# A change to a kernel

A Trainium2 kernel in Tile for eight cores. Each change is traced through the code before it is run; then its result is given, and at the end why.

## The inputs

From the reference program:

~~~python
D_MODEL = 2048
BATCH = 1
SEQ = 256
DEPTH = 2
PLE_DIM = 256
N_EVEN = (DEPTH + 1) // 2
N_ODD = DEPTH // 2
CHUNK = 64
CONV_W = 4
EPS = 1e-6
A_DK = 128
A_WIDTH = D_MODEL // 2
A_HEADS = A_WIDTH // A_DK
A_DV = A_WIDTH // A_HEADS
A_QK = A_HEADS * A_DK
B_WIDTH = D_MODEL // 2
B_BLOCK = 128
B_BLOCKS = B_WIDTH // B_BLOCK
LRU_C = 8.0
C_DK = 128
C_DV = 256
C_WIDTH = D_MODEL
C_HEADS = C_WIDTH // C_DV
C_QK = C_HEADS * C_DK
EVEN_IN = 2 * A_QK + 2 * A_WIDTH + 2 * B_WIDTH
EVEN_MIX = A_WIDTH + B_WIDTH
ODD_IN = 2 * C_QK + 3 * C_WIDTH + 2 * C_HEADS
ODD_MIX = C_WIDTH
kernel_name = "hybrid_hgrn2_rglru_mlstm_trunk"
~~~

The reference program's inputs, by name, type and shape, before any split over the cores:

~~~text
x: bfloat16 [1, 256, 2048]
p: bfloat16 [2, 1, 256, 256]
e_norm: bfloat16 [1, 2048]
e_w_in: bfloat16 [1, 2048, 6144]
a_lb_logits: bfloat16 [2, 1024]
a_norm: bfloat16 [1, 1024]
b_conv_w: bfloat16 [1, 4, 1024]
b_conv_b: bfloat16 [1, 1024]
b_w_r: bfloat16 [1, 8, 128, 128]
b_b_r: bfloat16 [1, 1024]
b_w_i: bfloat16 [1, 8, 128, 128]
b_b_i: bfloat16 [1, 1024]
b_lambda: bfloat16 [1, 1024]
e_w_out: bfloat16 [1, 2048, 2048]
o_norm: bfloat16 [1, 2048]
o_w_in: bfloat16 [1, 2048, 8208]
c_conv_w: bfloat16 [1, 4, 2048]
c_conv_b: bfloat16 [1, 2048]
c_b_i: bfloat16 [1, 8]
c_b_f: bfloat16 [1, 8]
c_norm: bfloat16 [1, 2048]
o_w_out: bfloat16 [1, 2048, 2048]
ple_w: bfloat16 [2, 256, 2048]
ple_norm: bfloat16 [2, 2048]
ple_gate_w: bfloat16 [2, 2048, 2048]
final_norm: bfloat16 [2048]
~~~

## The kernel

This version passes the check below. Parts that the changes do not touch are left out, as marked.

~~~python
import math
import numpy as np
import ml_dtypes
import concourse.bass as bass
from concourse import mybir
from concourse.libnrt import PhysicalAddress, get_dma_mask_from_physical
BF = mybir.dt.bfloat16
F32 = mybir.dt.float32
F16 = mybir.dt.float16
AF = mybir.ActivationFunctionType
OP = mybir.AluOpType
EPS = 1e-6
GRP = [list(range(8))]
def input_shard_spec():
    a = ("core_a", "core_b", "hbm")
    b = ("hbm", "core_a", "core_b")
    return {
        "x": (None, None, "hbm"),
        "e_norm": (None, "hbm"),
        "e_w_in": (None, "hbm", None),
        "a_lb_logits": (None, a),
        "a_norm": (None, a),
# ... lines 23 to 39 left out
    }
def _consts():
    bf = ml_dtypes.bfloat16
    i = np.arange(128)
    ident = np.eye(128, dtype=np.float32)
    s, t = i[:, None], i[None, :]
    masks = [s == t]
    for n in (1, 2, 4, 8, 16, 32, 64):
        masks.append((s // (2 * n) == t // (2 * n)) & ((s // n) % 2 == 0) & ((t // n) % 2 == 1))
    masks = np.stack(masks, 1).astype(bf)
    upper = (s <= t).astype(np.float32)
    cb = np.concatenate([masks.reshape(128, 1024), upper.astype(bf), np.where(s <= t, 0.0, 1e30).astype(bf)], 1)
    return ident.astype(bf), cb
def kernel(tc, ins, outs):
# ... lines 54 to 61 left out
    V, S, G, T = nc.vector, nc.scalar, nc.gpsimd, nc.tensor
    par_v = pidv % 2
    oth_a = (pida + 1) % 2
    pair = pid // 2
    SYNC = mybir.DependencyInfo(mybir.DependencyClass.Sync, mybir.DependencyReason.DATA)
# ... lines 67 to 70 left out
    ):
        cnt = [0]
        phase = {}
        def sb(shape, dt=F32, name=None, keep=False, tag=None):
            cnt[0] += 1
            nm = f"{name or 't'}_{cnt[0]}"
            if tag:
                return ap.tile(shape, dt, name=nm, tag=tag)
            if keep:
                return ap.tile(shape, dt, name=nm)
            size = math.prod(shape[1:]) * (4 if dt == F32 else 2)
            size = -(-size // 256) * 256
            j = phase.get(size, 0)
            phase[size] = j + 1
            return ap.tile(shape, dt, name=nm, tag=f"s{size}_{j}")
        def psum(bank, dt=F32):
            cnt[0] += 1
            return pp.tile([128, 512 if dt == F32 else 1024], dt, name=f"ps_{cnt[0]}", tag=f"b{bank}")
        def mm(o, l, r, st, sp):
            return T.matmul(o, l, r, start=st, stop=sp, skip_group_check=True)
        loads = []
        def load(dst, src, parts=1):
            n = dst.shape[1] // parts
            for i in range(parts):
                sl = slice(i * n, (i + 1) * n)
                d = nc.sync.dma_start(out=dst[:, sl], in_=src[:, sl])
                if len(loads) >= DEPTH:
                    tc.add_manual_dep(d.ins, loads[-DEPTH].ins.name, SYNC, reason="few loads ahead of an exchange")
                loads.append(d)
        def table(name):
            S.preload_act_table_set(name)
        DEPTH = 3
        LNEXP, TANH = "natural_log_exp_and_others", "exp_and_others"
        bR = lambda r: (r % 2) * 4 + r // 2
        ident = wp.tile([128, 128], BF, name="ident")
        nc.scalar.dma_start(out=ident[:], in_=ident_d[:, :])
        xn = wp.tile([128, 2, 1024], BF, name="xn", tag="xn")
        for h in range(2):
            nc.sync.dma_start(out=xn[:, h, :], in_=ins["x"][0, h * 128:(h + 1) * 128, :])
        rr = lambda n: n.rearrange("o (r c) -> (o r) c", c=128)
        rows_a = wp.tile([8, 128], BF, name="rows_a")
        rows_b = wp.tile([11, 128], BF, name="rows_b")
        rows_c = wp.tile([16, 128], BF, name="rows_c")
# ... lines 114 to 121 left out
        rowt = wp.tile([1, 514], BF, name="rowt")
        ew = ins["e_w_in"][0].rearrange("(k p) c -> p k c", p=128)
        we = {}
        masks = wp.tile([128, 10, 128], BF, name="masks")
        wri = wp.tile([128, 2, 128], BF, name="wri")
        for nm, gi in (("f", 1), ("q", 0), ("xb", 4), ("i", 2), ("za", 3), ("zb", 5)):
            wi = len(we)
            if wi % 2 == 0:
                wpair = wp.tile([128, 2, 8, 256], BF, name=f"we_{wi}", tag=f"wr{wi // 2}")
# ... lines 131 to 137 left out
        xc_nat = wp.tile([128, 2, 256], BF, name="xc_nat")
        ple = wp.tile([128, 2, 2, 2, 256], BF, name="ple", tag="xn")
# ... lines 140 to 143 left out
        weo = wp.tile([128, 16, 256], BF, name="weo", tag="weo")
# ... lines 145 to 161 left out
        wg = [wp.tile([128, 16, 256], BF, name="wg0")]
        load(wg[0][:], kp(ins["ple_gate_w"][0]), 4)
        ow = kp(ins["o_w_in"][0])
        wkq = wp.tile([128, 16, 256], BF, name="wkq")
        load(wkq[:], ow[:, :, bass.ds(par * 1024 + pair * 256, 256)], 4)
        wv = wp.tile([128, 16, 272], BF, name="wv")
        wog = wp.tile([128, 16, 256], BF, name="wog")
        wz = wp.tile([128, 16, 256], BF, name="wz", tag="wr0")
        woo = wp.tile([128, 16, 256], BF, name="woo", tag="wr1")
        wg.append(wp.tile([128, 16, 256], BF, name="wg1", tag="wr2"))
# ... lines 172 to 177 left out
        ev_x = wp.tile([128, 2], F32, name="ev_x")
        ev_u = {nm: wp.tile([128, 256], F16, name=f"ev_u{nm}") for nm in we}
        ev_kq = wp.tile([128, 259], F16, name="ev_kq")
        ev_y = [wp.tile([128, 8, 2, 128], F16, name=f"ev_y{h}") for h in range(2)]
        ev_h1 = [wp.tile([128, 8, 2, 128], BF, name=f"ev_h1{h}") for h in range(2)]
        ev_h2 = [wp.tile([128, 8, 2, 128], BF, name=f"ev_h2{h}") for h in range(2)]
        ev_y2 = [wp.tile([128, 8, 2, 128], F16, name=f"ev_y2{h}") for h in range(2)]
        ev_h3 = [wp.tile([128, 8, 2, 128], BF, name=f"ev_h3{h}") for h in range(2)]
        ev_f = [wp.tile([128, 8, 258], BF, name=f"ev_f{h}") for h in range(2)]
        ev_ple = wp.tile([8, 512], F32, name="ev_ple")
        ev_ss = wp.tile([8, 256], F32, name="ev_ss")
# ... lines 189 to 195 left out
        slot = {r.name: cc.sems[i] for i, r in enumerate(recvs)}
        def gather(dst, src, pat):
            sem = slot[dst.name]
            inc = cc.remote_dma_broadcast_einops(dst[:], src, remote_sem=sem, repeat=pat)
            cc.wait_inc(sem, inc, acquire=[dst[:]])
        def swap(buf, dst, src):
            sem = slot[buf.name]
            for arm in tc.SwitchCoreId([mybir.EngineType.Pool], n=128):
                me = arm.pa.phys
                pa = PhysicalAddress.from_phys(me ^ 1)
                mask = get_dma_mask_from_physical(me, me ^ 1)
                cc.remote_dma(dst, src, remote_sem=sem, pid=pa.pnc, routing_id=pa.rid, dma_engine_mask=mask)
            cc.wait_inc(sem, bin(mask).count("1"), acquire=[buf[:]])
        table(LNEXP)
        ones_w = wp.tile([128, 512], BF, name="ones_w")
        V.memset(ones_w[:], 1.0)
        ones_bf = ones_w[:, 0:128]
        def warm(n, bank):
            t = psum(bank)
            for _ in range(n):
                mm(t[:], ones_bf, ones_w[:], True, True)
        ones_f = wp.tile([128, 128], F32, name="ones_f")
        V.memset(ones_f[:], 1.0)
        def const_col(val, p=128):
            t = wp.tile([p, 1], F32, name=f"cc{cnt[0]}")
            cnt[0] += 1
            V.memset(t[:], val)
            return t
# ... lines 224 to 228 left out
        lna_c = const_col(2.0 * lnalpha + math.log(EPS))
        ssx = sb([128, 2], F32, "ssx")
        hT = sb([128, 8, 256], F16, "hT")
        sqk = hT[:].rearrange("p k t -> p (k t)")[:, 0:1024]
        sqj = hT[:].rearrange("p k t -> p (k t)")[:, 1024:2048]
        identf = wp.tile([128, 128], F32, name="identf")
        enc = wp.tile([128, 8], F32, name="enc")
        V.tensor_copy(identf[:], ident[:])
        V.tensor_tensor_reduce(sqk, xn[:, 0, :], xn[:, 0, :], 1.0, 0.0, OP.mult, OP.add, ssx[:, 0:1])
        S.activation(sqj, xn[:, 1, :], AF.Square, accum_out=ssx[:, 1:2])
        swap(ev_x, ev_x[:], ssx[:])
        warm(8, 0)
        tps = []
        for h in range(2):
            tp = psum(5 + h, BF)
            for j in range(8):
                T.transpose(tp[:, j * 128:(j + 1) * 128], xn[:, h, j * 128:(j + 1) * 128], ident[:])
            tps.append(tp)
            if h == 0:
                pca = psum(4, BF)
                T.transpose(pca[:, 0:8], rows_a[:, :], ident[0:8, 0:8])
                V.tensor_scalar(out=enc[:], in0=pca[:, 0:8], scalar1=1.0 / 16, scalar2=None, op0=OP.mult)
        warm(4, 0)
        for h in range(2):
            V.tensor_tensor(
                out=hT[:, :, h * 128:(h + 1) * 128], in0=tps[h][:].rearrange("p (k t) -> p k t", k=8),
                in1=enc[:].unsqueeze(2).to_broadcast([128, 8, 128]), op=OP.mult)
        rsx = sb([128, 2], F32, "rsx")
        V.tensor_add(rsx[:], ssx[:], ev_x[:])
        S.activation(rsx[:], rsx[:], AF.Ln, scale=1.0 / 2048, bias=eps_c[:])
        S.activation(rsx[:], rsx[:], AF.Exp, scale=-0.5, bias=ln16_c[:])
        drs = sb([128, 2, 128], F32, "drs")
        for h in range(2):
            V.tensor_scalar(out=drs[:, h, :], in0=identf[:], scalar1=rsx[:, h:h + 1], scalar2=None, op0=OP.mult)
        def s1_mm(nm, p, a):
            for k in range(8):
                mm(p[:, a * 256:(a + 1) * 256], we[nm][:, k, a * 128:(a + 1) * 128], hT[:, k, :], k == 0, k == 7)
        def s1_send(nm, p):
            snd = sb([128, 256], F16, "snd")
            S.activation(snd[:], p[:, bass.ds(oth_a * 256, 256)], AF.Copy)
            swap(ev_u[nm], ev_u[nm][:], snd[:])
        def s1_sum(nm, p, out, tmp=None):
            us = out if tmp is None else tmp
            V.tensor_add(us, p[:, bass.ds(par_v * 256, 256)], ev_u[nm][:])
            V.tensor_mul(out, us, rsxb[:])
        f_ps = psum(0)
# ... lines 275 to 284 left out
        pcol = wp.tile([128, 11], F32, name="pcol")
        V.tensor_copy(pcol[:], pcb[:, 0:11])
        col = lambda i: pcol[:, i:i + 1]
        prm = wp.tile([128, 16], F32, name="prm")
# ... lines 289 to 294 left out
        V.tensor_scalar(out=prm[:, 8:9], in0=col(10), scalar1=-1.0, scalar2=0.0, op0=OP.mult, op1=OP.max)
        V.tensor_scalar(out=prm[:, 11:13], in0=pcol[:, 8:10], scalar1=0.5, scalar2=None, op0=OP.mult)
        V.tensor_scalar(out=prm[:, 13:14], in0=col(2), scalar1=0.5, scalar2=None, op0=OP.mult)
        hb_r, hb_i, anh = prm[:, 11:12], prm[:, 12:13], prm[:, 13:14]
        def mkdiag(cols, base, nm):
            d = wp.tile([128, 4, 128], BF, name=f"diag_{nm}")
            for j in range(4):
                V.tensor_scalar(out=d[:, j, :], in0=ident[:], scalar1=cols[:, base + j:base + j + 1], scalar2=None, op0=OP.mult)
            return d
        diag_b = mkdiag(pcol, 3, "b")
        V.tensor_add(prm[:, 8:9], prm[:, 8:9], prm[:, 7:8])
        V.tensor_scalar(out=prm[:, 9:10], in0=prm[:, 8:9], scalar1=4.0, scalar2=None, op0=OP.mult)
        V.tensor_scalar(out=prm[:, 10:11], in0=prm[:, 8:9], scalar1=-4.0, scalar2=None, op0=OP.mult)
        sp4, nsp4 = prm[:, 9:10], prm[:, 10:11]
        xbp = sb([128, 259], F16, "xbp")
        V.memset(xbp[:, 0:3], 0.0)
        q_ps = psum(1)
        s1_mm("q", q_ps, 0)
        s1_mm("q", q_ps, 1)
        s1_send("q", q_ps)
        uf = sb([128, 256], F32, "uf")
        s1_sum("f", f_ps, uf[:])
        thf = sb([128, 256], F32, "thf", tag="thA")
        S.activation(thf[:], uf[:], AF.Tanh, scale=0.5)
        V.tensor_scalar(out=prm[:, 2:3], in0=prm[:, 1:2], scalar1=-0.25, scalar2=0.25, op0=OP.mult, op1=OP.add)
        V.tensor_scalar(out=prm[:, 3:4], in0=prm[:, 1:2], scalar1=0.25, scalar2=0.75, op0=OP.mult, op1=OP.add)
        V.tensor_scalar(out=prm[:, 4:5], in0=prm[:, 1:2], scalar1=0.25, scalar2=-0.25, op0=OP.mult, op1=OP.add)
        c1, c0, nc1 = prm[:, 2:3], prm[:, 3:4], prm[:, 4:5]
        x_ps = psum(2)
        s1_mm("xb", x_ps, 0)
        s1_mm("xb", x_ps, 1)
        s1_send("xb", x_ps)
        F = [sb([128, 256], F32, "fg")]
        V.tensor_scalar(out=F[0][:], in0=thf[:], scalar1=c1, scalar2=c0, op0=OP.mult, op1=OP.add)
        K = [sb([128, 256], F16, "K0")]
        V.tensor_scalar(out=K[0][:], in0=thf[:], scalar1=nc1, scalar2=c1, op0=OP.mult, op1=OP.add)
        uq = sb([128, 256], F32, "uq")
        s1_sum("q", q_ps, uq[:])
        thq = sb([128, 256], F32, "thq", tag="thB")
        S.activation(thq[:], uq[:], AF.Tanh, scale=0.5)
        def view(t, n):
            return t[:].rearrange("p (b two n) -> p b two n", two=2, n=n)
        def halves(i):
            n = 1 << i
            Fv = F[i][:].rearrange("p (b two) -> p b two", two=2)
            nb = 128 // n
            return n, nb, Fv, Fv[:, :, 0:1].to_broadcast([128, nb, n]), Fv[:, :, 1:2].to_broadcast([128, nb, n])
        def k_level(i):
            n, nb, Fv, bq, bk = halves(i)
            K.append(sb([128, 256], F16, "K"))
            S.activation(view(K[-1], n)[:, :, 1, :], view(K[i], n)[:, :, 1, :], AF.Copy)
            V.tensor_mul(view(K[-1], n)[:, :, 0, :], view(K[i], n)[:, :, 0, :], bk)
            F.append(sb([128, nb], F32, "F2"))
            V.tensor_mul(F[-1][:].unsqueeze(2), Fv[:, :, 0:1], Fv[:, :, 1:2])
        def q_level(i):
            n, nb, Fv, bq, bk = halves(i)
            Q.append(sb([128, 256], F16, "Q"))
            S.activation(view(Q[-1], n)[:, :, 0, :], view(Q[i], n)[:, :, 0, :], AF.Copy)
            V.tensor_mul(view(Q[-1], n)[:, :, 1, :], view(Q[i], n)[:, :, 1, :], bq)
        def score(l, q):
            for h in range(2):
                hs = slice(h * 128, (h + 1) * 128)
                mm(at_ps[h, l // 4][:, (l % 4) * 128:(l % 4 + 1) * 128], K[max(l - 1, 0)][:, hs], q[:, hs], True, True)
        k_level(0)
        Q0 = sb([128, 256], F16, "Q0")
        V.scalar_tensor_tensor(out=Q0[:], in0=thq[:], scalar=1.0, in1=uq[:], op0=OP.add, op1=OP.mult)
        Q = [sb([128, 256], F16, "Q1")]
        V.tensor_mul(Q[0][:], Q0[:], F[0][:])
        at_ps = {(h, b): psum(4 + 2 * h + b) for h in range(2) for b in range(2)}
        v_ps = psum(3)
        v3 = v_ps[:].rearrange("p (h f) -> p h f", h=2)
        for h in range(2):
            for k in range(8):
                mm(v_ps[:, h * 256:(h + 1) * 256], hT[:, k, h * 128:(h + 1) * 128], we["i"][:, k, :], k == 0, k == 7)
        k_level(1)
        q_level(0)
        sndv = sb([128, 2, 128], F16, "snd")
        S.activation(sndv[:], v3[:, :, bass.ds(oth_a * 128, 128)], AF.Copy)
        swap(ev_u["i"], ev_u["i"][:], sndv[:].rearrange("p h f -> p (h f)"))
        s1_sum("xb", x_ps, xbp[:, 3:259], sb([128, 256], F32, "uxb")[:])
        k_level(2)
        q_level(1)
        za_ps = psum(0)
        s1_mm("za", za_ps, 0)
        score(0, Q0)
        score(1, Q[0])
        cv_ps = psum(2)
        for j in range(4):
            mm(cv_ps[:, 0:256], diag_b[:, j, :], xbp[:, j:j + 256], j == 0, j == 3)
        xc = sb([128, 256], F16, "xc")
        S.activation(xc[:], cv_ps[:, 0:256], AF.Identity, bias=col(7))
        s1_mm("za", za_ps, 1)
        s1_send("za", za_ps)
        k_level(3)
        q_level(2)
        score(2, Q[1])
        score(3, Q[2])
        zb_ps = psum(1)
        s1_mm("zb", zb_ps, 0)
        mm(cv_ps[:, 256:512], wri[:, 0, :], xc[:], True, True)
        mm(cv_ps[:, 0:256], wri[:, 1, :], xc[:], True, True)
        thr = sb([128, 256], F32, "thr")
        S.activation(thr[:], cv_ps[:, 256:512], AF.Tanh, scale=0.5, bias=hb_r)
        k_level(4)
        q_level(3)
        thi = sb([128, 256], F32, "thi")
        S.activation(thi[:], cv_ps[:, 0:256], AF.Tanh, scale=0.5, bias=hb_i)
        k_level(5)
        q_level(4)
        aa = sb([128, 256], F32, "aa")
        S.activation(aa[:], thr[:], AF.Exp, scale=nsp4, bias=nsp4)
        vs = sb([128, 2, 128], F32, "vs")
        V.tensor_add(vs[:], v3[:, :, bass.ds(par_v * 128, 128)], ev_u["i"][:].rearrange("p (h f) -> p h f", h=2))
        v_bf = sb([128, 2, 128], F16, "v_bf")
        for h in range(2):
            V.tensor_scalar(out=v_bf[:, h, :], in0=vs[:, h, :], scalar1=rsx[:, h:h + 1], scalar2=None, op0=OP.mult)
        score(4, Q[3])
        score(5, Q[4])
        s1_mm("zb", zb_ps, 1)
        s1_send("zb", zb_ps)
        thc = sb([128, 256], F32, "thc")
        S.activation(thc[:], thr[:], AF.Tanh, scale=sp4, bias=sp4)
        k_level(6)
        q_level(5)
        q_level(6)
        a2 = sb([128, 256], F32, "a2")
        S.activation(a2[:], aa[:], AF.Square)
        score(6, Q[5])
        score(7, Q[6])
        am = {}
        def masked(h, b):
            am[h, b] = sb([128, 4, 128], F16, "am")
            V.tensor_mul(am[h, b][:], at_ps[h, b][:].rearrange("p (l t) -> p l t", l=4), masks[:, 4 * b:4 * b + 4, :])
        uza = sb([128, 256], F32, "uza")
        s1_sum("za", za_ps, uza[:])
        thza = sb([128, 256], F32, "thza", tag="thA")
        S.activation(thza[:], uza[:], AF.Tanh, scale=0.5)
        table(LNEXP)
        masked(0, 0)
        mu = thc
        V.scalar_tensor_tensor(out=mu[:], in0=a2[:], scalar=1.0, in1=thc[:], op0=OP.add, op1=OP.mult)
        V.tensor_scalar(out=mu[:], in0=mu[:], scalar1=1e-18, scalar2=None, op0=OP.max)
        S.activation(mu[:], mu[:], AF.Ln)
        S.activation(mu[:], mu[:], AF.Exp, scale=0.5, bias=lnh_c[:])
        masked(1, 0)
        masked(0, 1)
        masked(1, 1)
        o_ps = psum(3)
        mm(o_ps[:, 256:384], K[7][:, 0:128], Q[7][:, 128:256], True, True)
        ax = sb([128, 128], F16, "ax")
        S.activation(ax[:], o_ps[:, 256:384], AF.Copy)
        for h in range(2):
            hs = slice(h * 128, (h + 1) * 128)
            for l in range(8):
                mm(o_ps[:, hs], v_bf[:, h, :], am[h, l // 4][:, l % 4, :], l == 0, (h == 0 and l == 7))
            if h == 1:
                mm(o_ps[:, hs], v_bf[:, 0, :], ax[:], False, True)
        gx = sb([128, 256], F32, "gx")
        V.scalar_tensor_tensor(out=gx[:], in0=thi[:], scalar=1.0, in1=xc[:], op0=OP.add, op1=OP.mult)
        V.tensor_mul(gx[:], gx[:], mu[:])
        hh = sb([128, 256], F32, "hh")
        V.tensor_tensor_scan(hh[:], aa[:], gx[:], 0.0, OP.mult, OP.add)
        gza = sb([128, 256], F32, "gza")
        V.scalar_tensor_tensor(out=gza[:], in0=thza[:], scalar=1.0, in1=uza[:], op0=OP.add, op1=OP.mult)
        uzb = sb([128, 256], F32, "uzb")
        s1_sum("zb", zb_ps, uzb[:])
        szb = sb([128, 256], F32, "szb", tag="thB")
        V.tensor_scalar(out=szb[:], in0=uzb[:], scalar1=-80.0, scalar2=None, op0=OP.max)
        S.activation(szb[:], szb[:], AF.Exp, scale=-1.0)
        S.activation(szb[:], szb[:], AF.Ln, bias=1.0)
        S.activation(szb[:], szb[:], AF.Exp, scale=-1.0)
        sqo = sb([128, 256], BF, "sqo")
        ms_ps = psum(0)
        rso = sb([128, 256], F32, "rso")
        S.activation(sqo[:], o_ps[:, 0:256], AF.Square)
        mm(ms_ps[:, 0:256], ones_bf, sqo[:], True, True)
        S.activation(rso[:], ms_ps[:, 0:256], AF.Ln, scale=1.0 / 128, bias=eps4_c[:])
        S.activation(rso[:], rso[:], AF.Exp, scale=-0.5)
        V.tensor_mul(hh[:], hh[:], uzb[:])
        V.tensor_mul(gza[:], o_ps[:, 0:256], gza[:])
        ysend = [sb([128, 2, 128], F16, "ysend") for _ in range(2)]
# ... lines 476 to 483 left out
        pc2 = wp.tile([128, 16], F32, name="pc2")
# ... lines 485 to 487 left out
        rbc = wp.tile([128, 514], F32, name="rbc")
# ... lines 489 to 492 left out
        pn1_b, fn_b, cbi, cbf = rbc[:, 0:256], rbc[:, 256:512], rbc[:, 512:513], rbc[:, 513:514]
        prm2 = wp.tile([128, 8], F32, name="prm2")
        V.tensor_scalar(out=prm2[:, 0:2], in0=pc2[:, 4:6], scalar1=0.5, scalar2=None, op0=OP.mult)
        V.tensor_scalar(out=prm2[:, 2:4], in0=pc2[:, 2:4], scalar1=0.5, scalar2=None, op0=OP.mult)
        V.tensor_scalar(out=prm2[:, 4:6], in0=pc2[:, 14:16], scalar1=0.5, scalar2=None, op0=OP.mult)
        onorm = pc2[:, 0:2].unsqueeze(2).to_broadcast([128, 2, 128])
        xT = sb([128, 2, 2, 128], F32, "xT", keep=True)
# ... lines 500 to 513 left out
        pl = [sb([128, 2, 256], F32, "pl", keep=True) for _ in range(2)]
        ssrow = sb([1, 512], F32, "ssrow")
        for d in range(2):
# ... lines 517 to 526 left out
            if d == 0:
                S.activation(sq[:], pl[d][:], AF.Square)
                for a in range(2):
                    mm(r_p[0:1, 0:256], ones_w[:, 0:1], sq[:, a, :], a == 0, a == 1)
            else:
                sc = sb([128, 2], F32, "sc")
                for a in range(2):
                    S.activation(sq[:, a, :], pl[d][:, a, :], AF.Square, accum_out=sc[:, a:a + 1])
                    mm(r_p[0:1, a * 128:(a + 1) * 128], sc[:, a:a + 1], identf[:], True, True)
            V.tensor_copy(ssrow[:, d * 256:(d + 1) * 256], r_p[0:1, 0:256])
        gather(ev_ple, ssrow[:], "R p f -> S (R p) f")
        rs_p = psum(5)
        mm(rs_p[:, 0:256], ones_f[0:8, :], ev_ple[:, 0:256], True, True)
        rs0 = sb([128, 256], F32, "rs0")
        S.activation(rs0[:], rs_p[:, 0:256], AF.Ln, scale=1.0 / 2048, bias=eps_c[:])
        S.activation(rs0[:], rs0[:], AF.Exp, scale=-0.5)
        rs_c = psum(6)
        for h in range(2):
            mm(rs_c[:, h:h + 1], ev_ple[:, 256 + h * 128:256 + (h + 1) * 128], ones_f[0:8, 0:1], True, True)
        rs1 = sb([128, 2], F32, "rs1", keep=True)
        S.activation(rs1[:], rs_c[:, 0:2], AF.Ln, scale=1.0 / 2048, bias=eps_c[:])
        S.activation(rs1[:], rs1[:], AF.Exp, scale=-0.5)
        table(TANH)
        plg = sb([128, 2, 256], F32, "plg")
        for a in range(2):
            V.scalar_tensor_tensor(out=pl[0][:, a, :], in0=pl[0][:, a, :], scalar=prm2[:, a:a + 1], in1=rs0[:], op0=OP.mult, op1=OP.mult)
            V.tensor_scalar(out=plg[:, a, :], in0=pl[0][:, a, :], scalar1=pc2[:, a:a + 1], scalar2=None, op0=OP.mult)
        h1 = [sb([128, 2, 128], F32, "h1", keep=True) for _ in range(2)]
        h1g = [sb([128, 2, 128], F32, "h1g") for _ in range(2)]
        h1b = [sb([128, 2, 128], BF, "h1b") for _ in range(2)]
        for h in range(2):
            p = psum(h)
            for c in range(2):
                for k in range(16):
                    mm(p[:, c * 128:(c + 1) * 128], weo[:, k, c * 128:(c + 1) * 128], ev_y[h][:, k % 8, k // 8, :], k == 0, k == 15)
            p3 = p[:, 0:256].rearrange("p (c t) -> p c t", c=2)
            V.tensor_add(h1b[h][:], p3, xT[:, :, h, :])
            gather(ev_h1[h], h1b[h][:], "R p a t -> S p R a t")
            V.tensor_add(h1[h][:], p3, xT[:, :, h, :])
            V.tensor_tensor(out=h1g[h][:], in0=h1[h][:], in1=onorm, op=OP.mult)
        diag_k = {0: mkdiag(pc2, 6, "own"), 1: mkdiag(pc2, 10, "recv")}
        for a in range(2):
            V.tensor_scalar(out=pl[1][:, a, :], in0=pl[1][:, a, :], scalar1=rs1[:, a:a + 1], scalar2=0.5, op0=OP.mult, op1=OP.mult)
            V.tensor_mul(pl[1][:, a, :], pl[1][:, a, :], pn1_b)
        h2 = [sb([128, 2, 128], F32, "h2", keep=True) for _ in range(2)]
        h2b = [sb([128, 2, 128], BF, "h2b") for _ in range(2)]
        ss2_p = psum(4)
        for h in range(2):
            hs = slice(h * 128, (h + 1) * 128)
            p = psum(2 + h)
            for c in range(2):
                for k in range(16):
                    mm(p[:, c * 128:(c + 1) * 128], wg[0][:, 2 * bR(k // 2) + k % 2, c * 128:(c + 1) * 128], ev_h1[h][:, k // 2, k % 2, :], k == 0, k == 15)
            th = sb([128, 2, 128], F32, "thg")
            S.activation(th[:], p[:, 0:256].rearrange("p (c t) -> p c t", c=2), AF.Tanh, scale=0.5)
            tg = sb([128, 2, 128], F32, "tg")
            V.scalar_tensor_tensor(out=tg[:], in0=th[:], scalar=1.0, in1=plg[:, :, hs], op0=OP.add, op1=OP.mult)
            V.tensor_add(h2b[h][:], tg[:], h1g[h][:])
            gather(ev_h2[h], h2b[h][:], "R p a t -> S p R a t")
            V.scalar_tensor_tensor(out=h2[h][:], in0=th[:], scalar=1.0, in1=pl[0][:, :, hs], op0=OP.add, op1=OP.mult)
            V.tensor_add(h2[h][:], h2[h][:], h1[h][:])
            sq = sb([128, 2, 128], BF, "sq2")
            S.activation(sq[:], h2[h][:], AF.Square)
            for c in range(2):
                mm(ss2_p[0:1, hs], ones_w[:, 0:1], sq[:, c, :], c == 0, c == 1)
        ss2 = sb([1, 256], F32, "ss2")
        V.tensor_copy(ss2[:], ss2_p[0:1, 0:256])
        table(LNEXP)
        gather(ev_ss, ss2[:], "R p f -> S (R p) f")
        phase.clear()
        kt = [(r, a, 2 * bR(r) + a) for r in range(8) for a in range(2)]
        def s4(w, c0_, c1_, o, h):
            for i, (r, a, k) in enumerate(kt):
                mm(o, w[:, k, c0_:c1_], ev_h2[h][:, r, a, :], i == 0, i == 15)
        kq_ps = psum(0)
        for h in range(2):
            for a in range(2):
                s4(wkq, a * 128, (a + 1) * 128, kq_ps[:, a * 256 + h * 128:a * 256 + (h + 1) * 128], h)
        rsb_p = psum(5)
        mm(rsb_p[:, 0:256], ones_f[0:8, :], ev_ss[:, :], True, True)
        for h in range(2):
            mm(rsb_p[:, 256 + h:257 + h], ev_ss[:, h * 128:(h + 1) * 128], ones_f[0:8, 0:1], True, True)
        rsb = sb([128, 258], F32, "rsb", keep=True)
        S.activation(rsb[:], rsb_p[:, 0:258], AF.Ln, scale=1.0 / 2048, bias=eps_c[:])
        S.activation(rsb[:], rsb[:], AF.Exp, scale=-0.5)
        rsc = lambda h: rsb[:, 256 + h:257 + h]
        kqs = sb([128, 256], F16, "kqs")
# ... lines 614 to 627 left out
        kq = sb([128, 512], F16, "kq")
        def conv(s, src):
            for j in range(4):
                mm(kqc_ps[:, s * 256:(s + 1) * 256], diag_k[s][:, j, :], src[:, j:j + 256], j == 0, j == 3)
        def conv_out(s):
            t1 = sb([128, 256], F32, "t1")
            S.activation(t1[:], kqc_ps[:, s * 256:(s + 1) * 256], AF.Tanh, scale=0.5, bias=prm2[:, 4 + s:5 + s])
            t2 = sb([128, 256], F32, "t2")
            V.tensor_scalar(out=t2[:], in0=kqc_ps[:, s * 256:(s + 1) * 256], scalar1=pc2[:, 14 + s:15 + s], scalar2=None, op0=OP.add)
            dst = oth_v if s == 0 else par_v
            V.scalar_tensor_tensor(out=kq[:, bass.ds(dst * 256, 256)], in0=t1[:], scalar=1.0, in1=t2[:], op0=OP.add, op1=OP.mult)
# ... lines 639 to 654 left out
        V.tensor_scalar(out=gcol[:, 1, :], in0=gcol[:, 1, :], scalar1=0.0, scalar2=None, op0=OP.min)
# ... lines 656 to 685 left out
        V.scalar_tensor_tensor(out=w0[:, 0:128], in0=M_r[:, 0:128], scalar=acol[:, 0:1], in1=mb, op0=OP.subtract, op1=OP.max)
        V.tensor_scalar(out=w0[:, 128:256], in0=M_r[:, 128:256], scalar1=acol[:, 0:1], scalar2=0.0, op0=OP.subtract, op1=OP.max)
        V.scalar_tensor_tensor(out=w1[:], in0=M_r[:, 128:256], scalar=acol[:, 1:2], in1=mb, op0=OP.subtract, op1=OP.max)
# ... lines 689 to 702 left out
        V.tensor_scalar(out=m_r[:], in0=m_r[:], scalar1=-24.0, scalar2=None, op0=OP.max)
# ... lines 704 to 707 left out
        V.tensor_tensor(out=os_[:], in0=og_ps[:].rearrange("p (a t) -> p a t", a=2), in1=rsb2, op=OP.mult)
# ... lines 709 to 729 left out
        D = sb([128, 256], F32, "D")
# ... lines 731 to 733 left out
        gg = sb([128, 2, 256], F32, "gg")
        def z_in(h):
            hs = slice(h * 128, (h + 1) * 128)
            V.tensor_tensor(out=zs[:, :, hs], in0=z3[:, :, hs], in1=rsb[:, hs].unsqueeze(1).to_broadcast([128, 2, 128]), op=OP.mult)
            V.tensor_scalar(out=sz[:, :, hs], in0=zs[:, :, hs], scalar1=-80.0, scalar2=None, op0=OP.max)
        def z_sig(h):
            hs = slice(h * 128, (h + 1) * 128)
            S.activation(sz[:, :, hs], sz[:, :, hs], AF.Exp, scale=-1.0)
            S.activation(sz[:, :, hs], sz[:, :, hs], AF.Ln, bias=1.0)
            S.activation(sz[:, :, hs], sz[:, :, hs], AF.Exp, scale=-1.0)
        z_in(0)
        V.tensor_tensor(out=gg[:], in0=n3, in1=os_[:], op=OP.mult)
# ... lines 746 to 750 left out
        y2s = [sb([128, 2, 128], F16, "y2s") for _ in range(2)]
        def y_out(h):
            hs = slice(h * 128, (h + 1) * 128)
            V.tensor_mul(gg[:, :, hs], gg[:, :, hs], zs[:, :, hs])
            V.tensor_tensor(out=gg[:, :, hs], in0=gg[:, :, hs], in1=D[:, hs].unsqueeze(1).to_broadcast([128, 2, 128]), op=OP.mult)
            V.tensor_mul(y2s[h][:], gg[:, :, hs], sz[:, :, hs])
            gather(ev_y2[h], y2s[h][:], "R p a t -> S p R a t")
# ... lines 758 to 760 left out
        y_out(1)
        table(TANH)
        warm(10, 0)
        phase.clear()
        h3 = [sb([128, 2, 128], F32, "h3", keep=True) for _ in range(2)]
        h3b = [sb([128, 2, 128], BF, "h3b") for _ in range(2)]
        h3n = [sb([128, 256], F32, "h3n", keep=True) for _ in range(2)]
        for h in range(2):
            p = psum(h)
            for c in range(2):
                for k in range(16):
                    mm(p[:, c * 128:(c + 1) * 128], woo[:, k, c * 128:(c + 1) * 128], ev_y2[h][:, k // 2, k % 2, :], k == 0, k == 15)
            p3 = p[:, 0:256].rearrange("p (c t) -> p c t", c=2)
            V.tensor_add(h3b[h][:], p3, h2[h][:])
            gather(ev_h3[h], h3b[h][:], "R p a t -> S p R a t")
            V.tensor_add(h3[h][:], p3, h2[h][:])
            tp = psum(2 + h)
            for c in range(2):
                T.transpose(tp[:, c * 128:(c + 1) * 128], h3[h][:, c, :], identf[:])
            V.tensor_copy(h3n[h][:], tp[:, 0:256])
        for h in range(2):
            p = psum(4 + h)
            for i, (r, a, k) in enumerate(kt):
                mm(p[:, 0:256], ev_h3[h][:, r, a, :], wg[1][:, k, :], i == 0, i == 15)
            th = sb([128, 256], F32, "thg1")
            S.activation(th[:], p[:, 0:256], AF.Tanh, scale=0.5)
# ... lines 787 to 798 left out
        fin2 = wp.tile([128, 2, 8, 256], BF, name="fin2", tag="weo")
# ... lines 800 to 812 left out
~~~

## The check

Each version is built for the chip and then run in the instruction-level simulator with its race detector on. The run must end, and the outputs must be finite and agree with the reference within bounds. A version can fail by a data race, a semaphore race, a deadlock, NaN or inf, wrong values, a read of memory that it has not written, or a refusal by the build. The simulator fills memory that was never written with NaN and refuses most reads of bytes that still belong to an earlier tile. Tile gives a tile its slot at its first write; tiles of one tag take their slots in the order in which the code first writes them, while other ready work may be reordered; a deadlock over slots is found when the kernel is built.

## Change 1, to the kernel above

~~~diff
--- before.py
+++ after.py
@@ -99,7 +99,7 @@
                 loads.append(d)
         def table(name):
             S.preload_act_table_set(name)
-        DEPTH = 3
+        DEPTH = 2
         LNEXP, TANH = "natural_log_exp_and_others", "exp_and_others"
         bR = lambda r: (r % 2) * 4 + r // 2
         ident = wp.tile([128, 128], BF, name="ident")
@@ -229,26 +229,23 @@
         lna_c = const_col(2.0 * lnalpha + math.log(EPS))
         ssx = sb([128, 2], F32, "ssx")
         hT = sb([128, 8, 256], F16, "hT")
-        sqk = hT[:].rearrange("p k t -> p (k t)")[:, 0:1024]
-        sqj = hT[:].rearrange("p k t -> p (k t)")[:, 1024:2048]
+        sqj = sb([128, 1024], F16, "sqj")
         identf = wp.tile([128, 128], F32, name="identf")
         enc = wp.tile([128, 8], F32, name="enc")
         V.tensor_copy(identf[:], ident[:])
-        V.tensor_tensor_reduce(sqk, xn[:, 0, :], xn[:, 0, :], 1.0, 0.0, OP.mult, OP.add, ssx[:, 0:1])
-        S.activation(sqj, xn[:, 1, :], AF.Square, accum_out=ssx[:, 1:2])
+        for h in range(2):
+            S.activation(sqj[:], xn[:, h, :], AF.Square, accum_out=ssx[:, h:h + 1])
         swap(ev_x, ev_x[:], ssx[:])
-        warm(8, 0)
-        tps = []
-        for h in range(2):
-            tp = psum(5 + h, BF)
+        warm(4, 0)
+        tps = [psum(5, BF), psum(6, BF)]
+        pca = psum(4, BF)
+        for h in range(2):
             for j in range(8):
-                T.transpose(tp[:, j * 128:(j + 1) * 128], xn[:, h, j * 128:(j + 1) * 128], ident[:])
-            tps.append(tp)
+                T.transpose(tps[h][:, j * 128:(j + 1) * 128], xn[:, h, j * 128:(j + 1) * 128], ident[:])
             if h == 0:
-                pca = psum(4, BF)
                 T.transpose(pca[:, 0:8], rows_a[:, :], ident[0:8, 0:8])
                 V.tensor_scalar(out=enc[:], in0=pca[:, 0:8], scalar1=1.0 / 16, scalar2=None, op0=OP.mult)
-        warm(4, 0)
+        warm(2, 0)
         for h in range(2):
             V.tensor_tensor(
                 out=hT[:, :, h * 128:(h + 1) * 128], in0=tps[h][:].rearrange("p (k t) -> p k t", k=8),
@@ -308,30 +305,6 @@
         sp4, nsp4 = prm[:, 9:10], prm[:, 10:11]
         xbp = sb([128, 259], F16, "xbp")
         V.memset(xbp[:, 0:3], 0.0)
-        q_ps = psum(1)
-        s1_mm("q", q_ps, 0)
-        s1_mm("q", q_ps, 1)
-        s1_send("q", q_ps)
-        uf = sb([128, 256], F32, "uf")
-        s1_sum("f", f_ps, uf[:])
-        thf = sb([128, 256], F32, "thf", tag="thA")
-        S.activation(thf[:], uf[:], AF.Tanh, scale=0.5)
-        V.tensor_scalar(out=prm[:, 2:3], in0=prm[:, 1:2], scalar1=-0.25, scalar2=0.25, op0=OP.mult, op1=OP.add)
-        V.tensor_scalar(out=prm[:, 3:4], in0=prm[:, 1:2], scalar1=0.25, scalar2=0.75, op0=OP.mult, op1=OP.add)
-        V.tensor_scalar(out=prm[:, 4:5], in0=prm[:, 1:2], scalar1=0.25, scalar2=-0.25, op0=OP.mult, op1=OP.add)
-        c1, c0, nc1 = prm[:, 2:3], prm[:, 3:4], prm[:, 4:5]
-        x_ps = psum(2)
-        s1_mm("xb", x_ps, 0)
-        s1_mm("xb", x_ps, 1)
-        s1_send("xb", x_ps)
-        F = [sb([128, 256], F32, "fg")]
-        V.tensor_scalar(out=F[0][:], in0=thf[:], scalar1=c1, scalar2=c0, op0=OP.mult, op1=OP.add)
-        K = [sb([128, 256], F16, "K0")]
-        V.tensor_scalar(out=K[0][:], in0=thf[:], scalar1=nc1, scalar2=c1, op0=OP.mult, op1=OP.add)
-        uq = sb([128, 256], F32, "uq")
-        s1_sum("q", q_ps, uq[:])
-        thq = sb([128, 256], F32, "thq", tag="thB")
-        S.activation(thq[:], uq[:], AF.Tanh, scale=0.5)
         def view(t, n):
             return t[:].rearrange("p (b two n) -> p b two n", two=2, n=n)
         def halves(i):
@@ -355,92 +328,116 @@
             for h in range(2):
                 hs = slice(h * 128, (h + 1) * 128)
                 mm(at_ps[h, l // 4][:, (l % 4) * 128:(l % 4 + 1) * 128], K[max(l - 1, 0)][:, hs], q[:, hs], True, True)
+        q_ps = psum(1)
+        s1_mm("q", q_ps, 0)
+        s1_mm("q", q_ps, 1)
+        uf = sb([128, 256], F32, "uf")
+        s1_sum("f", f_ps, uf[:])
+        thf = sb([128, 256], F32, "thf", tag="thA")
+        S.activation(thf[:], uf[:], AF.Tanh, scale=0.5)
+        s1_send("q", q_ps)
+        V.tensor_scalar(out=prm[:, 2:3], in0=prm[:, 1:2], scalar1=-0.25, scalar2=0.25, op0=OP.mult, op1=OP.add)
+        V.tensor_scalar(out=prm[:, 3:4], in0=prm[:, 1:2], scalar1=0.25, scalar2=0.75, op0=OP.mult, op1=OP.add)
+        V.tensor_scalar(out=prm[:, 4:5], in0=prm[:, 1:2], scalar1=0.25, scalar2=-0.25, op0=OP.mult, op1=OP.add)
+        c1, c0, nc1 = prm[:, 2:3], prm[:, 3:4], prm[:, 4:5]
+        F = [sb([128, 256], F32, "fg")]
+        K = [sb([128, 256], F16, "K0")]
+        V.tensor_scalar(out=K[0][:], in0=thf[:], scalar1=nc1, scalar2=c1, op0=OP.mult, op1=OP.add)
+        V.tensor_scalar(out=F[0][:], in0=thf[:], scalar1=c1, scalar2=c0, op0=OP.mult, op1=OP.add)
         k_level(0)
+        k_level(1)
+        x_ps = psum(2)
+        s1_mm("xb", x_ps, 0)
+        s1_mm("xb", x_ps, 1)
+        uq = sb([128, 256], F32, "uq")
+        s1_sum("q", q_ps, uq[:])
+        thq = sb([128, 256], F32, "thq", tag="thB")
+        S.activation(thq[:], uq[:], AF.Tanh, scale=0.5)
+        s1_send("xb", x_ps)
+        k_level(2)
         Q0 = sb([128, 256], F16, "Q0")
         V.scalar_tensor_tensor(out=Q0[:], in0=thq[:], scalar=1.0, in1=uq[:], op0=OP.add, op1=OP.mult)
         Q = [sb([128, 256], F16, "Q1")]
         V.tensor_mul(Q[0][:], Q0[:], F[0][:])
         at_ps = {(h, b): psum(4 + 2 * h + b) for h in range(2) for b in range(2)}
+        q_level(0)
+        k_level(3)
+        q_level(1)
         v_ps = psum(3)
         v3 = v_ps[:].rearrange("p (h f) -> p h f", h=2)
         for h in range(2):
             for k in range(8):
                 mm(v_ps[:, h * 256:(h + 1) * 256], hT[:, k, h * 128:(h + 1) * 128], we["i"][:, k, :], k == 0, k == 7)
-        k_level(1)
-        q_level(0)
+        k_level(4)
+        q_level(2)
+        s1_sum("xb", x_ps, xbp[:, 3:259], sb([128, 256], F32, "uxb")[:])
         sndv = sb([128, 2, 128], F16, "snd")
         S.activation(sndv[:], v3[:, :, bass.ds(oth_a * 128, 128)], AF.Copy)
         swap(ev_u["i"], ev_u["i"][:], sndv[:].rearrange("p h f -> p (h f)"))
-        s1_sum("xb", x_ps, xbp[:, 3:259], sb([128, 256], F32, "uxb")[:])
-        k_level(2)
-        q_level(1)
+        k_level(5)
+        q_level(3)
+        k_level(6)
+        q_level(4)
+        q_level(5)
         za_ps = psum(0)
         s1_mm("za", za_ps, 0)
-        score(0, Q0)
-        score(1, Q[0])
         cv_ps = psum(2)
         for j in range(4):
             mm(cv_ps[:, 0:256], diag_b[:, j, :], xbp[:, j:j + 256], j == 0, j == 3)
         xc = sb([128, 256], F16, "xc")
         S.activation(xc[:], cv_ps[:, 0:256], AF.Identity, bias=col(7))
+        q_level(6)
+        score(0, Q0)
+        score(1, Q[0])
+        score(2, Q[1])
         s1_mm("za", za_ps, 1)
         s1_send("za", za_ps)
-        k_level(3)
-        q_level(2)
-        score(2, Q[1])
+        mm(cv_ps[:, 256:512], wri[:, 0, :], xc[:], True, True)
+        mm(cv_ps[:, 0:256], wri[:, 1, :], xc[:], True, True)
         score(3, Q[2])
+        score(4, Q[3])
+        thr = sb([128, 256], F32, "thr")
+        S.activation(thr[:], cv_ps[:, 256:512], AF.Tanh, scale=0.5, bias=hb_r)
+        thi = sb([128, 256], F32, "thi")
+        S.activation(thi[:], cv_ps[:, 0:256], AF.Tanh, scale=0.5, bias=hb_i)
         zb_ps = psum(1)
         s1_mm("zb", zb_ps, 0)
-        mm(cv_ps[:, 256:512], wri[:, 0, :], xc[:], True, True)
-        mm(cv_ps[:, 0:256], wri[:, 1, :], xc[:], True, True)
-        thr = sb([128, 256], F32, "thr")
-        S.activation(thr[:], cv_ps[:, 256:512], AF.Tanh, scale=0.5, bias=hb_r)
-        k_level(4)
-        q_level(3)
-        thi = sb([128, 256], F32, "thi")
-        S.activation(thi[:], cv_ps[:, 0:256], AF.Tanh, scale=0.5, bias=hb_i)
-        k_level(5)
-        q_level(4)
+        score(5, Q[4])
+        score(6, Q[5])
         aa = sb([128, 256], F32, "aa")
         S.activation(aa[:], thr[:], AF.Exp, scale=nsp4, bias=nsp4)
-        vs = sb([128, 2, 128], F32, "vs")
-        V.tensor_add(vs[:], v3[:, :, bass.ds(par_v * 128, 128)], ev_u["i"][:].rearrange("p (h f) -> p h f", h=2))
-        v_bf = sb([128, 2, 128], F16, "v_bf")
-        for h in range(2):
-            V.tensor_scalar(out=v_bf[:, h, :], in0=vs[:, h, :], scalar1=rsx[:, h:h + 1], scalar2=None, op0=OP.mult)
-        score(4, Q[3])
-        score(5, Q[4])
-        s1_mm("zb", zb_ps, 1)
-        s1_send("zb", zb_ps)
         thc = sb([128, 256], F32, "thc")
         S.activation(thc[:], thr[:], AF.Tanh, scale=sp4, bias=sp4)
-        k_level(6)
-        q_level(5)
-        q_level(6)
-        a2 = sb([128, 256], F32, "a2")
-        S.activation(a2[:], aa[:], AF.Square)
-        score(6, Q[5])
-        score(7, Q[6])
         am = {}
         def masked(h, b):
             am[h, b] = sb([128, 4, 128], F16, "am")
             V.tensor_mul(am[h, b][:], at_ps[h, b][:].rearrange("p (l t) -> p l t", l=4), masks[:, 4 * b:4 * b + 4, :])
+        vs = sb([128, 2, 128], F32, "vs")
+        V.tensor_add(vs[:], v3[:, :, bass.ds(par_v * 128, 128)], ev_u["i"][:].rearrange("p (h f) -> p h f", h=2))
+        v_bf = sb([128, 2, 128], F16, "v_bf")
+        for h in range(2):
+            V.tensor_scalar(out=v_bf[:, h, :], in0=vs[:, h, :], scalar1=rsx[:, h:h + 1], scalar2=None, op0=OP.mult)
+        masked(0, 0)
         uza = sb([128, 256], F32, "uza")
         s1_sum("za", za_ps, uza[:])
         thza = sb([128, 256], F32, "thza", tag="thA")
         S.activation(thza[:], uza[:], AF.Tanh, scale=0.5)
+        a2 = sb([128, 256], F32, "a2")
+        S.activation(a2[:], aa[:], AF.Square)
+        s1_mm("zb", zb_ps, 1)
+        s1_send("zb", zb_ps)
         table(LNEXP)
-        masked(0, 0)
+        score(7, Q[6])
+        o_ps = psum(3)
+        mm(o_ps[:, 256:384], K[7][:, 0:128], Q[7][:, 128:256], True, True)
         mu = thc
         V.scalar_tensor_tensor(out=mu[:], in0=a2[:], scalar=1.0, in1=thc[:], op0=OP.add, op1=OP.mult)
         V.tensor_scalar(out=mu[:], in0=mu[:], scalar1=1e-18, scalar2=None, op0=OP.max)
         S.activation(mu[:], mu[:], AF.Ln)
         S.activation(mu[:], mu[:], AF.Exp, scale=0.5, bias=lnh_c[:])
+        masked(0, 1)
         masked(1, 0)
-        masked(0, 1)
         masked(1, 1)
-        o_ps = psum(3)
-        mm(o_ps[:, 256:384], K[7][:, 0:128], Q[7][:, 128:256], True, True)
         ax = sb([128, 128], F16, "ax")
         S.activation(ax[:], o_ps[:, 256:384], AF.Copy)
         for h in range(2):
@@ -449,6 +446,13 @@
                 mm(o_ps[:, hs], v_bf[:, h, :], am[h, l // 4][:, l % 4, :], l == 0, (h == 0 and l == 7))
             if h == 1:
                 mm(o_ps[:, hs], v_bf[:, 0, :], ax[:], False, True)
+        uzb = sb([128, 256], F32, "uzb")
+        s1_sum("zb", zb_ps, uzb[:])
+        szb = sb([128, 256], F32, "szb", tag="thB")
+        V.tensor_scalar(out=szb[:], in0=uzb[:], scalar1=-80.0, scalar2=None, op0=OP.max)
+        S.activation(szb[:], szb[:], AF.Exp, scale=-1.0)
+        S.activation(szb[:], szb[:], AF.Ln, bias=1.0)
+        S.activation(szb[:], szb[:], AF.Exp, scale=-1.0)
         gx = sb([128, 256], F32, "gx")
         V.scalar_tensor_tensor(out=gx[:], in0=thi[:], scalar=1.0, in1=xc[:], op0=OP.add, op1=OP.mult)
         V.tensor_mul(gx[:], gx[:], mu[:])
@@ -456,13 +460,6 @@
         V.tensor_tensor_scan(hh[:], aa[:], gx[:], 0.0, OP.mult, OP.add)
         gza = sb([128, 256], F32, "gza")
         V.scalar_tensor_tensor(out=gza[:], in0=thza[:], scalar=1.0, in1=uza[:], op0=OP.add, op1=OP.mult)
-        uzb = sb([128, 256], F32, "uzb")
-        s1_sum("zb", zb_ps, uzb[:])
-        szb = sb([128, 256], F32, "szb", tag="thB")
-        V.tensor_scalar(out=szb[:], in0=uzb[:], scalar1=-80.0, scalar2=None, op0=OP.max)
-        S.activation(szb[:], szb[:], AF.Exp, scale=-1.0)
-        S.activation(szb[:], szb[:], AF.Ln, bias=1.0)
-        S.activation(szb[:], szb[:], AF.Exp, scale=-1.0)
         sqo = sb([128, 256], BF, "sqo")
         ms_ps = psum(0)
         rso = sb([128, 256], F32, "rso")
@@ -535,6 +532,17 @@
                     mm(r_p[0:1, a * 128:(a + 1) * 128], sc[:, a:a + 1], identf[:], True, True)
             V.tensor_copy(ssrow[:, d * 256:(d + 1) * 256], r_p[0:1, 0:256])
         gather(ev_ple, ssrow[:], "R p f -> S (R p) f")
+        h1 = [sb([128, 2, 128], F32, "h1", keep=True) for _ in range(2)]
+        h1g = [sb([128, 2, 128], F32, "h1g") for _ in range(2)]
+        h1b = [sb([128, 2, 128], BF, "h1b") for _ in range(2)]
+        p2 = [psum(0), psum(1)]
+        for h in range(2):
+            for c in range(2):
+                for k in range(16):
+                    mm(p2[h][:, c * 128:(c + 1) * 128], weo[:, k, c * 128:(c + 1) * 128], ev_y[h][:, k % 8, k // 8, :], k == 0, k == 15)
+            p3 = p2[h][:, 0:256].rearrange("p (c t) -> p c t", c=2)
+            V.tensor_add(h1b[h][:], p3, xT[:, :, h, :])
+            gather(ev_h1[h], h1b[h][:], "R p a t -> S p R a t")
         rs_p = psum(5)
         mm(rs_p[:, 0:256], ones_f[0:8, :], ev_ple[:, 0:256], True, True)
         rs0 = sb([128, 256], F32, "rs0")
@@ -551,57 +559,53 @@
         for a in range(2):
             V.scalar_tensor_tensor(out=pl[0][:, a, :], in0=pl[0][:, a, :], scalar=prm2[:, a:a + 1], in1=rs0[:], op0=OP.mult, op1=OP.mult)
             V.tensor_scalar(out=plg[:, a, :], in0=pl[0][:, a, :], scalar1=pc2[:, a:a + 1], scalar2=None, op0=OP.mult)
-        h1 = [sb([128, 2, 128], F32, "h1", keep=True) for _ in range(2)]
-        h1g = [sb([128, 2, 128], F32, "h1g") for _ in range(2)]
-        h1b = [sb([128, 2, 128], BF, "h1b") for _ in range(2)]
-        for h in range(2):
-            p = psum(h)
-            for c in range(2):
-                for k in range(16):
-                    mm(p[:, c * 128:(c + 1) * 128], weo[:, k, c * 128:(c + 1) * 128], ev_y[h][:, k % 8, k // 8, :], k == 0, k == 15)
-            p3 = p[:, 0:256].rearrange("p (c t) -> p c t", c=2)
-            V.tensor_add(h1b[h][:], p3, xT[:, :, h, :])
-            gather(ev_h1[h], h1b[h][:], "R p a t -> S p R a t")
-            V.tensor_add(h1[h][:], p3, xT[:, :, h, :])
+        for h in range(2):
+            V.tensor_add(h1[h][:], p2[h][:, 0:256].rearrange("p (c t) -> p c t", c=2), xT[:, :, h, :])
             V.tensor_tensor(out=h1g[h][:], in0=h1[h][:], in1=onorm, op=OP.mult)
-        diag_k = {0: mkdiag(pc2, 6, "own"), 1: mkdiag(pc2, 10, "recv")}
-        for a in range(2):
-            V.tensor_scalar(out=pl[1][:, a, :], in0=pl[1][:, a, :], scalar1=rs1[:, a:a + 1], scalar2=0.5, op0=OP.mult, op1=OP.mult)
-            V.tensor_mul(pl[1][:, a, :], pl[1][:, a, :], pn1_b)
         h2 = [sb([128, 2, 128], F32, "h2", keep=True) for _ in range(2)]
         h2b = [sb([128, 2, 128], BF, "h2b") for _ in range(2)]
         ss2_p = psum(4)
-        for h in range(2):
-            hs = slice(h * 128, (h + 1) * 128)
-            p = psum(2 + h)
+        p4 = [psum(2), psum(3)]
+        sq2 = [sb([128, 2, 128], BF, "sq2") for _ in range(2)]
+        for h in range(2):
             for c in range(2):
                 for k in range(16):
-                    mm(p[:, c * 128:(c + 1) * 128], wg[0][:, 2 * bR(k // 2) + k % 2, c * 128:(c + 1) * 128], ev_h1[h][:, k // 2, k % 2, :], k == 0, k == 15)
+                    mm(p4[h][:, c * 128:(c + 1) * 128], wg[0][:, 2 * bR(k // 2) + k % 2, c * 128:(c + 1) * 128], ev_h1[h][:, k // 2, k % 2, :], k == 0, k == 15)
+        def ss_row(h):
+            for c in range(2):
+                mm(ss2_p[0:1, h * 128:(h + 1) * 128], ones_w[:, 0:1], sq2[h][:, c, :], c == 0, c == 1)
+        ss_row(0)
+        for h in range(2):
+            hs = slice(h * 128, (h + 1) * 128)
             th = sb([128, 2, 128], F32, "thg")
-            S.activation(th[:], p[:, 0:256].rearrange("p (c t) -> p c t", c=2), AF.Tanh, scale=0.5)
+            S.activation(th[:], p4[h][:, 0:256].rearrange("p (c t) -> p c t", c=2), AF.Tanh, scale=0.5)
             tg = sb([128, 2, 128], F32, "tg")
             V.scalar_tensor_tensor(out=tg[:], in0=th[:], scalar=1.0, in1=plg[:, :, hs], op0=OP.add, op1=OP.mult)
             V.tensor_add(h2b[h][:], tg[:], h1g[h][:])
             gather(ev_h2[h], h2b[h][:], "R p a t -> S p R a t")
             V.scalar_tensor_tensor(out=h2[h][:], in0=th[:], scalar=1.0, in1=pl[0][:, :, hs], op0=OP.add, op1=OP.mult)
             V.tensor_add(h2[h][:], h2[h][:], h1[h][:])
-            sq = sb([128, 2, 128], BF, "sq2")
-            S.activation(sq[:], h2[h][:], AF.Square)
-            for c in range(2):
-                mm(ss2_p[0:1, hs], ones_w[:, 0:1], sq[:, c, :], c == 0, c == 1)
-        ss2 = sb([1, 256], F32, "ss2")
-        V.tensor_copy(ss2[:], ss2_p[0:1, 0:256])
-        table(LNEXP)
-        gather(ev_ss, ss2[:], "R p f -> S (R p) f")
+            S.activation(sq2[h][:], h2[h][:], AF.Square)
         phase.clear()
         kt = [(r, a, 2 * bR(r) + a) for r in range(8) for a in range(2)]
         def s4(w, c0_, c1_, o, h):
             for i, (r, a, k) in enumerate(kt):
                 mm(o, w[:, k, c0_:c1_], ev_h2[h][:, r, a, :], i == 0, i == 15)
         kq_ps = psum(0)
+        ss2 = sb([1, 256], F32, "ss2")
+        warm(4, 1)
         for h in range(2):
             for a in range(2):
                 s4(wkq, a * 128, (a + 1) * 128, kq_ps[:, a * 256 + h * 128:a * 256 + (h + 1) * 128], h)
+                if h == 0 and a == 0:
+                    ss_row(1)
+                    V.tensor_copy(ss2[:], ss2_p[0:1, 0:256])
+                    table(LNEXP)
+                    gather(ev_ss, ss2[:], "R p f -> S (R p) f")
+        diag_k = {0: mkdiag(pc2, 6, "own"), 1: mkdiag(pc2, 10, "recv")}
+        for a in range(2):
+            V.tensor_scalar(out=pl[1][:, a, :], in0=pl[1][:, a, :], scalar1=rs1[:, a:a + 1], scalar2=0.5, op0=OP.mult, op1=OP.mult)
+            V.tensor_mul(pl[1][:, a, :], pl[1][:, a, :], pn1_b)
         rsb_p = psum(5)
         mm(rsb_p[:, 0:256], ones_f[0:8, :], ev_ss[:, :], True, True)
         for h in range(2):
@@ -765,8 +769,9 @@
         h3 = [sb([128, 2, 128], F32, "h3", keep=True) for _ in range(2)]
         h3b = [sb([128, 2, 128], BF, "h3b") for _ in range(2)]
         h3n = [sb([128, 256], F32, "h3n", keep=True) for _ in range(2)]
-        for h in range(2):
-            p = psum(h)
+        p5 = [psum(0), psum(1)]
+        for h in range(2):
+            p = p5[h]
             for c in range(2):
                 for k in range(16):
                     mm(p[:, c * 128:(c + 1) * 128], woo[:, k, c * 128:(c + 1) * 128], ev_y2[h][:, k // 2, k % 2, :], k == 0, k == 15)
@@ -774,6 +779,7 @@
             V.tensor_add(h3b[h][:], p3, h2[h][:])
             gather(ev_h3[h], h3b[h][:], "R p a t -> S p R a t")
             V.tensor_add(h3[h][:], p3, h2[h][:])
+        for h in range(2):
             tp = psum(2 + h)
             for c in range(2):
                 T.transpose(tp[:, c * 128:(c + 1) * 128], h3[h][:, c, :], identf[:])
~~~

### Trace

1. Hunks in order.
- `DEPTH` goes from 3 to 2, which alters the manual dependency between loads.
- The squares move into a new tile `sqj` [128,1024] F16. `tps` (banks 5, 6) and `pca` (bank 4) are named earlier, and the warm counts shrink.
- The q/f/xb block moves below the helper functions. The K and Q levels, scores, v, za, cv, zb, masks and `o_ps` are reordered over banks 0–7.
- The `uzb`/`szb` block moves above `gx`.
- The h1 matmuls and gathers move ahead of `rs_p`, with banks 0 and 1 held in `p2`. The adds into `h1` are split off.
- The h2 stage uses `p4` (banks 2, 3), `sq2` as a list of two tiles and a helper `ss_row`, with `ss2_p` in bank 4. `phase.clear()` now precedes `ss2`, its copy and its gather. `warm(4, 1)` is added, and `diag_k` moves down.
- The h3 stage names `p5` and splits off the transposes.

2. Does `DEPTH = 2` break the chain? For the third load (len 2), `loads[-2]` is load 0. For the fourth it is load 1. Each dependency points backwards at an existing instruction, so the index is legal and no cycle arises from it: `if len(loads) >= DEPTH`.

3. Squares. `S.activation(sqj[:], xn[:, h, :], AF.Square, accum_out=ssx[:, h:h + 1])` runs for h=0 and h=1. Both columns of `ssx` are written before `swap(ev_x, ev_x[:], ssx[:])`. `sqj` takes 1024·2 = 2048 bytes per partition. The total cannot be formed from what is printed, and the growth is small. `hT` is no longer scratch and is first written by the `enc` multiply, before `s1_mm` reads it.

4. Transposes. `tps[0]`, `tps[1]` and `pca` occupy banks 5, 6 and 4. `pca` is written by its transpose before `enc` reads it. The later `at_ps` tiles sit in 4 + 2h + b = 4, 5, 6, 7, and their first writes are scores, after the reads of `tps` and `pca` in code order. The writer of `pcb` is left out.

5. Are the K, Q and F lists filled before they are read? `k_level(0)` needs F[0] and K[0], and both are written just above it. `k_level(1)` then reads K[1] and F[1], appended by level 0. `q_level(0)` follows Q[0] and uses F[0]; `q_level(1)` follows `k_level(3)` and needs F[1]. In the middle, `q_level(3)` reads F[3], made by `k_level(2)`. Last, `q_level(6)` needs F[6], made by `k_level(5)`, and gives Q[7]. `score(7, Q[6])` reads K[6], and `o_ps` reads K[7], made by `k_level(6)`. All writers come first.

6. Bank reuse in this region.
- Bank 0: `f_ps` is last read at `s1_sum("f")`, before `za_ps`; `za_ps` is read at `uza`, before `ms_ps`.
- Bank 1: `q_ps` is read by its sum and its send before `zb_ps`.
- Bank 2: `x_ps` is read at `s1_sum("xb")`, before `cv_ps`.
- Bank 3: `v_ps` is read by `sndv` and by `vs`, and `V.tensor_add(vs[:], v3...` stands above `o_ps = psum(3)`.

Each old tile has its last access before its successor's first write, so no slot waits on a later instruction here.

7. Masks: `masked(0, 0)` needs levels 0–3 for h=0. Scores 0, 1, 2 and 3 are all above it. `masked(0, 1)`, `masked(1, 0)` and `masked(1, 1)` stand after `score(7, Q[6])`. The tag `thA` passes from `thf` (last read at F[0]) to `thza`, and `thB` from `thq` (last read at Q0) to `szb`. `mu` follows `a2` and `thc`. The operands are in order.

8. Could the exchanges deadlock? `s1_sum("f")` waits on `ev_u["f"]` and now precedes the q send. The f send lies in left-out lines. All cores run the same code, so q sent after the f sum waits only on f having been sent by the partner. The printed `swap` order f, q, xb, i, za, zb is the same on both sides of a pair. `slot[buf.name]` keeps one semaphore per buffer, so a wait is not met by another buffer's increments.

9. h1 stage. For h=0, `p2[0]` gets 2·16 matmuls with start at k=0, then `h1b[0]` is written and `gather(ev_h1[0]...)` follows; h=1 uses bank 1. The later `V.tensor_add(h1[h][:], p2[h]...` still reads those banks. The next printed users, `kq_ps = psum(0)` and `warm(4, 1)`, come after it. `h1g` is written before `h2b` reads it. `xT` and `onorm` come from above. This one holds.

10. h2 stage. The tiles are created by `sq2 = [sb([128, 2, 128], BF, "sq2") for _ in range(2)]`, which writes nothing. The gate matmuls fill `p4[0]` and `p4[1]` from `wg[0]` and `ev_h1`. Then `def ss_row(h)` and at once `ss_row(0)`. With h=0 that call emits, for c=0, `mm(ss2_p[0:1, 0:128], ones_w[:, 0:1], sq2[0][:, 0, :], True, False)`, and for c=1 the same with `sq2[0][:, 1, :]`, start False, stop True. Who has written `sq2[0]`?

11. The only printed writer is `S.activation(sq2[h][:], h2[h][:], AF.Square)`, the last line of the loop that follows the call. `h2[0]` itself is first written in that loop. In the old text the Square stood before the two matmuls in the same trip. Could dependency tracking move the read behind the later write? Dependencies follow the traced order: a read followed by a write is a write-after-read, so the Square must wait for the matmul, never the reverse. Nothing makes `ss_row(0)` wait for it.

12. What does the matmul find? `sq2[0]` has no first write before it, so it owns no slot at that point. Its tag is s512_j, with size 256·2 = 512 bytes. Any bytes there are either never written, hence NaN in the simulator, or belong to an earlier tile. The row sums for tokens 0–127 in `ss2` would come from them. The read itself is the first offence, before any value spreads through `gather(ev_ss...)`. Whether the builder names it when tracing or when a slot is sought cannot be told from the lines.

13. Is `ss_row(1)` similarly early? It is called inside the `kq_ps` loop at h=0, a=0, after the loop that writes `sq2[1]`, so its data exist. `ss2_p` in bank 4 stays live until `V.tensor_copy(ss2[:], ss2_p[0:1, 0:256])`. `ss2` is 1024 bytes, allocated after `phase.clear()`, and so takes s1024_0 from an early tile. `diag_k` and the `pl[1]` scaling are moved below; the printed users of `diag_k` are in `conv`, further down.

14. h3 stage: `p5` uses banks 0 and 1. `h3[h]` is written in the first loop and transposed in the second through banks 2 and 3. Writers precede readers.

15. Weighing: the reorderings in steps 2–9, 13 and 14 leave every printed writer ahead of its reader. Step 11 is certain on every schedule: the matmuls of `ss_row(0)` read `sq2[0]` before its only write. A deadlock report at build is possible for a tile with no slot, and NaN would be the follow-on, but the fault met first should be a read of a tile that was never written. The forecast is failure by that read.

Verdict before the run: it reads memory that it has not written, or goes out of bounds (chance of passing: 3 in 100).

### Result

The version read memory that it had not written, or went out of bounds.

~~~text
concourse.bass_interp.WorkerFailure: Worker process crashed during simulation: 1 (exit code 1), 2 (exit code 1), 3 (exit code 1), 4 (exit code 1), 5 (exit code 1), 6 (exit code 1), 7 (exit code 1), 8 (exit code 1)
Worker 1 raised RuntimeError: Attempt to read data for sbuf tensor sq2_130_1712 (id: 152) accessed memory that's potentially conflicting with
- F2_29_764 (line 85, id: 75)
(The other workers' errors are in this exception's `raised`, and on stderr.)
~~~

## Trying a fix

Step 11 found this fault. `sq2_130_1712` (id 152) is most likely `sq2[0]`, read by `ss_row(0)` before its Square. `F2_29_764` (line 85, id 75) is the earlier tile still owning those bytes. The repair must trace Square 0 before that call; `ss_row(1)` is already placed correctly.

~~~diff
--- before.py
+++ after.py
@@ -575,5 +575,4 @@
             for c in range(2):
                 mm(ss2_p[0:1, h * 128:(h + 1) * 128], ones_w[:, 0:1], sq2[h][:, c, :], c == 0, c == 1)
-        ss_row(0)
         for h in range(2):
             hs = slice(h * 128, (h + 1) * 128)
@@ -587,4 +586,6 @@
             V.tensor_add(h2[h][:], h2[h][:], h1[h][:])
             S.activation(sq2[h][:], h2[h][:], AF.Square)
+            if h == 0:
+                ss_row(0)
         phase.clear()
         kt = [(r, a, 2 * bR(r) + a) for r in range(8) for a in range(2)]
~~~

The two matmuls now follow the Square that fills `sq2[0]`, so they depend on it and its slot is taken before the read. The gate matmuls stay grouped and `ss_row(1)` stays inside the `kq_ps` loop. No tile or count is added. The remaining risk is a fault this crash hid: the new tag sequence after the earlier `phase.clear()`, or a bank whose users are left out. The printed order shows none. Chance of passing: 86 in 100.

The patched version passed the check.

The run confirms the order: with the call under the Square of h=0, the refused read is gone and no hidden fault shows; the patched version was not run on a chip. Since only that call moved, the pass also settles that the refused tile was `sq2[0]`. The patch cures the fault and gives up only the row sum's place ahead of the loop, where it could not work. By the printed order, a place just before `ss_row(1)` should also do; it was not run. The change's other hunks passed together, none tested alone.

## Why change 1 failed

The deciding rule, from the order of the code and borne out by the run, is that a read traced before its tile's first write is not ordered after that write. In the earlier kernel the Square preceded these matmuls in every trip of the loop, which protected them.

On a chip (not run) the code would sum whatever the slot held, by the message probably old F2 bytes, into `ss2` for tokens 0–127, and so into `rsb`: harm, with no refusal to stop it.

The trace in hindsight. The forecast was right, and steps 10 and 11 decided it.

Two doubts left open are settled: step 12's "Whether the builder names it" (the simulator's workers refused the read, so the build had let it through), and its choice between never-written and an earlier tile's bytes (the message names an earlier tile). Step 15's deadlock report at build did not come. Steps 4 and 8 rested partly on left-out lines, the writer of `pcb` and the send of f; the patched version's pass shows no fault there.

To carry over. When a change moves a read, or wraps it in a helper fed from a list of tiles, check at each place where the read is traced that the writer of its tile already stands above it, since creating the tile writes nothing.
